# A change to a kernel

A Trainium2 kernel in Tile. Each change is traced through the code before it is run; then its result is given, and at the end why.

## The inputs

From the reference program:

~~~python
D_MODEL = 1024
BATCH = 1
SEQ = 1024
DEPTH = 2
CTX_LEN = 256
GRID_W = 64
HEAD_DIM = 64
NA_HEADS = 6
NA_WIN_ROWS = 8
NA_WIN_COLS = 16
GLA_HEADS = 4
GLA_DK = 32
GLA_DV = 64
GLA_RANK = 16
GLA_GATE_NORM = 16.0
GLA_CHUNK = 64
GQA_Q_HEADS = 6
GQA_KV_HEADS = 2
GQA_REP = GQA_Q_HEADS // GQA_KV_HEADS
Q_BLOCK = 128
ROPE_THETA = 10000.0
ROPE_AXIS_PAIRS = HEAD_DIM // 4
FFN_HIDDEN = ((8 * D_MODEL + 3 * 256 - 1) // (3 * 256)) * 256
NA_W = NA_HEADS * HEAD_DIM
GLA_KW = GLA_HEADS * GLA_DK
GLA_VW = GLA_HEADS * GLA_DV
GQA_QW = GQA_Q_HEADS * HEAD_DIM
GQA_KVW = GQA_KV_HEADS * HEAD_DIM
MIX_W = NA_W + GLA_VW + GQA_QW
IN_WIDTHS = (NA_W, NA_W, NA_W, GLA_KW, GLA_KW, GLA_VW, GLA_VW, 2 * GLA_RANK, GQA_QW, GQA_KVW, GQA_KVW)
IN_COLS = sum(IN_WIDTHS)
IN_SPLITS = [int(s) for s in np.cumsum(IN_WIDTHS)[:-1]]
DEEPNORM_ALPHA = (2.0 * DEPTH) ** 0.25
DEEPNORM_BETA = (8.0 * DEPTH) ** -0.25
LN_EPS = 1e-5
RMS_EPS = 1e-6
kernel_name = 'hybrid_na_gla_gqa_dit_block'
def setup_inputs(seed: int = 0) -> dict:
    key = jax.random.key(seed)
    ks = jax.random.split(key, 20)
    def nrm(k, shape, scale):
        return jax.random.normal(k, shape, jnp.float32) * scale
    L = DEPTH
    return {
        'x': nrm(ks[0], (BATCH, SEQ, D_MODEL), 1.0),
        'c': nrm(ks[1], (BATCH, D_MODEL), 1.0),
        'ctx': nrm(ks[2], (BATCH, CTX_LEN, D_MODEL), 1.0),
        'c_ctx': nrm(ks[3], (D_MODEL,), 1.0),
        'w_ada': nrm(ks[4], (L, D_MODEL, 6 * D_MODEL), 0.5 * D_MODEL ** -0.5),
        'b_ada': nrm(ks[5], (L, 6 * D_MODEL), 0.02),
        'w_in': nrm(ks[6], (L, D_MODEL, IN_COLS), D_MODEL ** -0.5),
        'na_rpb': nrm(ks[7], (L, NA_HEADS, 2 * NA_WIN_ROWS - 1, 2 * NA_WIN_COLS - 1), 0.1),
        'gla_wa2': nrm(ks[8], (L, 2, GLA_RANK, GLA_KW), GLA_RANK ** -0.5),
        'gla_ba': nrm(ks[9], (L, 2, GLA_KW), 0.02),
        'gla_norm_w': 1.0 + nrm(ks[10], (L, GLA_DV), 0.05),
        'gqa_qnorm_w': 1.0 + nrm(ks[11], (L, HEAD_DIM), 0.05),
        'gqa_knorm_w': 1.0 + nrm(ks[12], (L, HEAD_DIM), 0.05),
        'w_out': nrm(ks[13], (L, MIX_W, D_MODEL), DEEPNORM_BETA * MIX_W ** -0.5),
        'ln1_g': 1.0 + nrm(ks[14], (L, D_MODEL), 0.05),
        'ln1_b': nrm(ks[15], (L, D_MODEL), 0.02),
        'w_ffn_in': nrm(ks[16], (L, D_MODEL, 2 * FFN_HIDDEN), D_MODEL ** -0.5),
        'w_ffn_out': nrm(ks[17], (L, FFN_HIDDEN, D_MODEL), DEEPNORM_BETA * FFN_HIDDEN ** -0.5),
        'ln2_g': 1.0 + nrm(ks[18], (L, D_MODEL), 0.05),
        'ln2_b': nrm(ks[19], (L, D_MODEL), 0.02),
    }
def setup_inputs(seed=0):
    import zlib
    import numpy as np
    out = dict(_drawn_inputs(seed))
    spreads = {}
    factors = {'ctx': 6.248,
     'c_ctx': 3.201,
     'b_ada': 5.595,
     'na_rpb': 64.0,
     'gla_wa2': 7.341,
     'gla_ba': 35.387,
     'gla_norm_w': 8.0,
     'gqa_qnorm_w': 8.0,
     'gqa_knorm_w': 8.0}
    for name, (base, spread) in spreads.items():
        noise = np.random.default_rng([zlib.crc32(name.encode()), seed]).standard_normal(out[name].shape)
        drawn = base * np.exp(spread * noise) if base else spread * noise
        out[name] = jnp.asarray(drawn.astype(out[name].dtype))
    for name, factor in factors.items():
        out[name] = (out[name] * factor).astype(out[name].dtype)
    return out
~~~

## The kernel

This version passes the check below. Parts that the changes do not touch are left out, as marked.

~~~python
from contextlib import ExitStack
import concourse.bass as bass
import concourse.tile as tile
from concourse import mybir
from concourse._compat import with_exitstack
F32 = mybir.dt.float32
F32R = mybir.dt.float32r
U32 = mybir.dt.uint32
I32 = mybir.dt.int32
AF = mybir.ActivationFunctionType
ALU = mybir.AluOpType
AX = mybir.AxisListType
# ... lines 13 to 15 left out
P = 128
NL = 2
D = 1024
KT = 8
SEQ = 1024
CTX = 256
NT = SEQ + CTX
FF = 2816
NFF = FF // P
ALPHA = (2.0 * NL) ** 0.25
LN_EPS = 1e-5
RMS_EPS = 1e-6
NEG = -3.0e38
FULL = ((0, 512), (512, 512), (1024, 256))
LAT = ((0, 512), (512, 512))
HCH = (2, 2, 3, 3, 3, 3, 3, 3)
NSLOT = 31
LEAD = 2
LN_LO = 3
AFF1, AFF2, AFF3 = "p", "p", "a"
LNC = (512, 512, 512, 512)
GROUPS = ((LAT[0:1], LAT[1:2], ((1024, 256),)), (LAT[0:1], LAT[1:2]))
# ... lines 38 to 47 stand in the diff
    act, dve, pool, pe = nc.scalar, nc.vector, nc.gpsimd, nc.tensor
    const = ctx.enter_context(tc.tile_pool(name="const", bufs=1))
    slots = ctx.enter_context(tc.tile_pool(name="slots", bufs=NSLOT))
    wp = ctx.enter_context(tc.tile_pool(name="wp", bufs=2))
    tmp = ctx.enter_context(tc.tile_pool(name="tmp", bufs=4))
    small = ctx.enter_context(tc.tile_pool(name="small", bufs=4))
    mod_p = ctx.enter_context(tc.tile_pool(name="modp", bufs=1))
    ps_p = ctx.enter_context(tc.tile_pool(name="ps_p", bufs=2, space=PSUM))
    ps_q = ctx.enter_context(tc.tile_pool(name="ps_q", bufs=2, space=PSUM))
    ps_x = ctx.enter_context(tc.tile_pool(name="ps_x", bufs=2, space=PSUM))
    ps_a = ctx.enter_context(tc.tile_pool(name="ps_a", bufs=2, space=PSUM))
# ... lines 59 to 64 stand in the diff
        return tmp.tile([P, 512], F32, tag="t5", name=name)
    def bank_p(name):
        return ps_p.tile([P, 512], F32, tag="p", name=name)
    def bank_q(name):
        return ps_q.tile([P, 512], F32, tag="q", name=name)
    def bank_x(name):
        return ps_x.tile([P, 512], F32, tag="x", name=name)
    def bank_a(name):
        return ps_a.tile([P, 512], F32, tag="a", name=name)
    def f(ap):
        return ap.bitcast(F32)
    cst = const.tile([P, NC_], F32, name="cst")
# ... lines 77 to 88 stand in the diff
    eps_ln = const.tile([P, 1], F32, name="eps_ln")
    dve.memset(eps_ln, LN_EPS)
    eps_rms = const.tile([P, 1], F32, name="eps_rms")
    dve.memset(eps_rms, RMS_EPS)
    one1 = const.tile([P, 1], F32, name="one1")
    dve.memset(one1, 1.0)
    ccr = const.tile([P, KT, 2], F32, name="ccr")
    nc.sync.dma_start(ccr, cc)
    scc = const.tile([P, KT, 32], F32, name="scc")
    dve.memset(scc, 0.0)
    act.activation(scc[:, :, 0:2], ccr, AF.Silu)
    vec = [const.tile([P, NV], F32, name=f"vec{l}") for l in range(NL)]
    for l in range(NL):
        nc.sync.dma_start(vec[l], vecs[l])
    kn8 = [const.tile([P, 1], F32, name=f"kn8{l}") for l in range(NL)]
    for l in range(NL):
# ... lines 105 to 112 left out
    def ada_end(l, streams, ps, sel):
        sb = t512("adasb")
# ... lines 115 to 118 left out
        for i, (part, half) in enumerate(streams):
            c0 = V_BADA + part * KT + half * 4
# ... lines 121 to 125 left out
        ps = bank_p("adaps")
# ... lines 127 to 167 left out
        for _ in range(n):
# ... lines 169 to 171 left out
                raw = apool.tile([P, 512], F32, tag="ada", name="adaw")
# ... lines 173 to 178 left out
    def modvec(l, which, gcol=None, bcol=None, gl=None):
        A = mod_p.tile([P, KT, 2], F32, name=f"mA{l}{which}")
        B = mod_p.tile([P, KT, 2], F32, name=f"mB{l}{which}")
# ... lines 182 to 196 left out
    def modulate(uh, ul, src, kt, l, which, t0, n, lo_eng):
        A, B = mvec[l, which]
# ... lines 199 to 203 left out
    def wunit(src, nk, cols, spare=False):
        raw = wp.tile([P, 1024], F32, tag="raw", name="wraw", bufs=2)
        if spare:
            hi, lo = slot(F32R, "whi2"), slot(F32R, "wlo2")
        else:
            hi = wp.tile([P, 1024], F32R, tag="whi", name="whi")
            lo = wp.tile([P, 1024], F32R, tag="wlo", name="wlo")
        n = nk * cols
        r3 = raw[:, :n].rearrange("p (k c) -> p k c", k=nk)
        nc.sync.dma_start(r3, src.rearrange("(k p) c -> p k c", p=P))
        act.copy(hi[:, :n], raw[:, :n])
        pace["w"] += 1
        (dve if pace["lo"] and pace["w"] % pace["lo"] == 0 else pool).tensor_tensor(
            out=lo[:, :n], in0=raw[:, :n], in1=f(hi[:, :n]), op=ALU.subtract)
        return (hi[:, :n].rearrange("p (k c) -> p k c", k=nk), lo[:, :n].rearrange("p (k c) -> p k c", k=nk))
    def w4(tag, name):
        return wp.tile([P, 1024], F32, tag=tag, name=name)
    def mm3(ps, wh, wl, xh, xl, t0, n, c0, cn, permuted=False, ks=None):
# ... lines 222 to 230 left out
        for k in ks or range(nk):
            a, b = wh[:, k, c0:c0 + cn], wl[:, k, c0:c0 + cn]
            r, q = pick(xh[k]), pick(xl[k])
# ... lines 234 to 236 left out
    pace = {"n": 0, "every": 1, "steps": 2, "w": 0, "lo": 0}
    def dense(src, xh, xl, tcs, evac, cols=P, permuted=False):
        wh, wl = wunit(src, len(xh), cols)
        products(wh, wl, xh, xl, tcs, evac, cols, permuted)
    def dense_by_group(units, xh, xl, groups):
        ws = [wunit(src, len(xh), cols, i >= 2) for i, (src, _, cols, _) in enumerate(units)]
# ... lines 243 to 249 stand in the diff
                pace["n"] += 1
                if pace["n"] % pace["every"] == 0:
                    ada_tick(pace["steps"])
# ... lines 253 to 263 stand in the diff
            dve.tensor_tensor(out=t, in0=y, in1=y, op=ALU.mult)
            dve.scalar_tensor_tensor(out=t, in0=t, scalar=-0.5, in1=v, op0=ALU.mult, op1=ALU.mult)
            dve.scalar_tensor_tensor(out=y, in0=t, scalar=1.5, in1=y, op0=ALU.add, op1=ALU.mult)
        return y
    def fsum(src, n):
        ps = bank_x("fs")
        for kt in range(KT):
            q = kt % 4
            pe.matmul(ps[32 * q:32 * q + 32, :n], lhsT=ones[:, 0:32], rhs=src(kt), start=(kt < 4), stop=(kt >= 4))
        sb = t512("fssb")
        act.copy(sb[:, :n], ps[:, :n])
        return sb
    def affine(eng, t, g, b):
        if eng == "a":
            act.activation(t, t, AF.Identity, scale=g, bias=b)
# ... lines 279 to 284 left out
    def layer_norm(z, t0, n, eps, consume, npool=NPOOL):
        sl = slice(t0, t0 + n)
        nb = n // P
        sb = fsum(lambda kt: z[kt][:, sl], n)
        mps = bank_x("mean")
        pe.matmul(mps[:, :n], lhsT=onesm, rhs=sb[:, :n], start=True, stop=True)
        msb = t512("meansb")
# ... lines 292 to 297 left out
        def sq(kt):
            q = t512("lnsq")
            act.activation(q[:, :n], z[kt][:, sl], AF.Square)
            return q[:, :n]
        sb = fsum(sq, n)
        vps = bank_x("var")
        for b in range(nb):
            pe.matmul(vps[:, b:b + 1], lhsT=sb[:, b * P:(b + 1) * P], rhs=onesm[:, 0:1], start=True, stop=True)
        y = rsqrt_cols(vps[:, :nb], nb, eps)
        rps = bank_x("rstd")
        for b in range(nb):
            pe.matmul(rps[:, b * P:(b + 1) * P], lhsT=y[:, b:b + 1].to_broadcast([P, P]), rhs=ident,
                      start=True, stop=True)
        rsb = t512("rstdsb")
        act.copy(rsb[:, :n], rps[:, :n])
        for kt in range(KT):
            if kt >= KT - npool:
                pool.tensor_tensor(out=z[kt][:, sl], in0=z[kt][:, sl], in1=rsb[:, :n], op=ALU.mult)
# ... lines 316 to 340 stand in the diff
        return ins
    def max_rows(mx, nb, Q2):
        nm = small.tile([P, 20], F32, tag="nm", name="nm", bufs=2)
        dve.tensor_scalar(nm[:, 0:nb].bitcast(F32R), mx, -1.0, None, ALU.mult)
        dve.scalar_tensor_tensor(out=nm[:, nb:2 * nb], in0=mx, scalar=-1.0, in1=nm[:, 0:nb],
                                 op0=ALU.mult, op1=ALU.subtract)
        ps = bank_x("nmT")
        pe.transpose(ps[:2 * nb, :P], nm[:, :2 * nb], ident)
# ... lines 349 to 355 stand in the diff
        return i
    def take(av, fin, c0, n):
        act.copy(fin[:, c0:c0 + n], av[:, :n])
    def finish(l, h, fin, acc, cacc, dst, view):
        nat = 64 * (h % 2)
        w = 256 if cacc is None else 320
        ps = bank_x("sums")
        for q in range(4):
            pe.matmul(ps[32 * q:32 * q + 32, 0:256], lhsT=ones[:, 0:32], rhs=acc[:, 256 * q:256 * q + 256],
                      start=True, stop=True)
        if cacc is not None:
            for q in range(4):
                pe.matmul(ps[32 * q:32 * q + 32, 256:320], lhsT=ones[:, 0:32], rhs=cacc[:, 64 * q:64 * q + 64],
                          start=True, stop=True)
        sb = t512("sumsb")
        act.copy(sb[:, :w], ps[:, :w])
        ri = small.tile([P, 20], F32, tag="ri", name="ri", bufs=2)
# ... lines 373 to 385 stand in the diff
                o, src = view(dst[nat:nat + 64, :], c0 + n * i, n)
                pool.tensor_tensor(out=o, in0=src(fin[rows, c0:c0 + n]), in1=src(fin[rows, c0 + n:c0 + 2 * n]),
                                   op=ALU.mult)
    QUADS = ((0, 512), (512, 512))
    xs = dram.tile([D, NT], F32, name="xs")
    onerow = dram.tile([2, NT], F32, name="onerow")
    one_sb = slot(F32R, "one_sb")
# ... lines 393 to 398 stand in the diff
        ada_now(0, ((1, half), (0, half)))
    modvec(0, 0)
    uh = [slot(F32R, f"uh{k}") for k in range(KT)]
    ul = [slot(F32R, f"ul{k}") for k in range(KT)]
    for (t0, n) in FULL:
        for kt in range(KT):
            xk = t512("xk")
            nc.sync.dma_start(xk[:, :n], xT[kt * P:(kt + 1) * P, t0:t0 + n] if t0 < SEQ else cT[kt * P:(kt + 1) * P, :])
            modulate(uh, ul, xk[:, :n], kt, 0, 0, t0, n, (dve, dve, pool)[kt % 3])
    for l in range(NL):
        last = l == NL - 1
        V = vec[l]
        TOK = LAT if last else FULL
        CT = ((1024, 256),)
        def win(c0, n):
            return w_in[l, :, c0:c0 + n]
        def evac_copy(dst, scale=1.0):
            def ev(ps, t0, n, _):
                if scale == 1.0:
                    act.copy(dst[:, t0:t0 + n], ps[:, :n])
                else:
                    act.activation(dst[:, t0:t0 + n], ps[:, :n], AF.Copy, scale=scale)
            return ev
# ... lines 422 to 425 left out
        units = ((win(1920, 32), ev_lr, 32, NT), (win(1280, P), evac_copy(gk), P, NT),
# ... lines 427 to 461 left out
        def a_mm(p, ga, gb, xk_):
            ps = bank_a("aps")
            rows = slice(64 * p, 64 * p + 64)
# ... lines 465 to 473 left out
        for i, t0, n in xt:
            for e in range(2):
                act.copy(X[i][:, e, :n], gqe[e][:, t0:t0 + n])
        for p, ga, gb in abanks:
            dst, src, n = a_mm(p, ga, gb, gk)
# ... lines 479 to 481 left out
        for lev in range(6):
# ... lines 483 to 493 left out
            pool.tensor_tensor(out=xk4[:, :, 1], in0=k4[:, :, 1], in1=j4[:, :, 1], op=ALU.mult)
            for p, ga, gb in abanks:
                dst, src, n = a_mm(p, ga, gb, xk_)
                dve.copy_predicated(dst, gm[:, lev].unsqueeze(1).to_broadcast([P, n, 64]), src)
            f4, h4, g4, j4 = hv(Fd, NT, w), hv(Hd, NT, w), hv(Gd, NT, w), hv(Jd, NT, w)
            nb = NT // (2 * w)
            def bc(ap):
                return ap.to_broadcast([P, nb, w])
            dve.tensor_tensor(out=g4[:, :, 0], in0=g4[:, :, 0], in1=bc(f4[:, :, 1, w - 1:w]), op=ALU.mult)
            pool.tensor_tensor(out=j4[:, :, 1], in0=j4[:, :, 1], in1=bc(h4[:, :, 0, 0:1]), op=ALU.mult)
            pool.tensor_tensor(out=f4[:, :, 1], in0=f4[:, :, 1], in1=bc(f4[:, :, 0, w - 1:w]), op=ALU.mult)
            pool.tensor_tensor(out=h4[:, :, 0], in0=h4[:, :, 0], in1=bc(h4[:, :, 1, 0:1]), op=ALU.mult)
        def put(i, t0, n, src, scale=1.0):
            hi = spool.tile([P, 512], F32R, tag="hl", name="sphi")
            lo = spool.tile([P, 512], F32R, tag="hl", name="splo")
# ... lines 509 to 516 stand in the diff
            dense(win(384 + i * P, P), uh, ul, FULL, lambda ps, t0, n, _, i=i: put(S_NK + i, t0, n, ps[:, :n], 0.125),
                  permuted=True)
            dense(win(i * P, P), uh, ul, TOK, lambda ps, t0, n, _, i=i: put(S_NQ + i, t0, n, ps[:, :n]), permuted=True)
        Vg = [slots.tile([P, 5, 256], F32, tag="s", name=f"Vg{i}") for i in range(2)]
        for m in range(2):
            vf = slot(F32, "vf")
            dense(win(1408 + m * P, P), uh, ul, FULL, evac_copy(vf))
            for g0, g1 in ((0, 4), (4, 5), (5, 9), (9, 10)):
                pt = bank_a("vt")
                for g in range(g0, g1):
                    pe.transpose(pt[:, (g - g0) * P:(g - g0 + 1) * P], vf[:, g * P:(g + 1) * P], ident)
                i, o = g0 // 5, g0 % 5
                act.copy(Vg[i][:, o:o + g1 - g0, m * P:(m + 1) * P],
                         pt[:, :(g1 - g0) * P].rearrange("p (g c) -> p g c", c=P))
# ... lines 531 to 535 left out
        for e, (src, t_) in enumerate(((Fd, 63), (Hd, 0))):
# ... lines 537 to 543 left out
        for e, src in enumerate((Gd, Jd)):
            kd = slot(F32, "kdt")
            for g0, g1 in ((0, 4), (4, 8), (8, 10)):
                pt = bank_a("kdp")
# ... lines 548 to 553 left out
        for p in range(2):
# ... lines 555 to 558 left out
            for par in range(2):
                for g0, g1 in ((0, 8), (8, 10)):
                    pt = bank_a("inc")
                    for g in range(g0, g1):
                        for e in range(2):
                            for hh in range(2):
                                h, r0 = 2 * p + hh, 64 * e + 32 * hh
# ... lines 566 to 568 left out
                    for e in range(2):
                        d = (par if e == 0 else par - 1)
                        runs = [(g0, g1)]
                        if e == 0 and par == 1:
                            runs = [(0, 7)] if g0 == 0 else [(8, 9), (9, 10)]
                        elif e == 1 and par == 0 and g0 == 0:
                            runs = [(1, 8)]
                        for a0, a1 in runs:
                            b0 = 0 if (e == 0 and par == 1 and a0 == 9) else a0 + d
                            for hh in range(2):
                                r0 = 64 * e + 32 * hh
                                act.copy(St[1 - par][r0:r0 + 32, b0:b0 + a1 - a0, hh * 64:hh * 64 + 64],
                                         pt[r0:r0 + 32, (a0 - g0) * 64:(a1 - g0) * 64].rearrange("p (g c) -> p g c", c=64))
            for i in range(1, NCH - 1):
                for e in range(2):
                    c, nx = order[e][i], order[e][i + 1]
                    d_ = slice(64 * e, 64 * e + 64)
# ... lines 586 to 627 stand in the diff
                for par in range(2):
                    ps = bank_a("ops")
                    first = True
                    for g in range(g0, g0 + ng):
                        c = 2 * g + par
                        pe.matmul(ps[:, (g - g0) * 64:(g - g0 + 1) * 64], lhsT=S[pr][par][:, g, :],
                                  rhs=FH[pr][:, c * 64:c * 64 + 64], start=first, stop=False)
                        first = False
                    for g in range(g0, g0 + ng):
                        for hh in range(2):
                            h = 2 * pr + hh
                            pe.matmul(ps[64 * hh:64 * hh + 64, (g - g0) * 64:(g - g0 + 1) * 64],
                                      lhsT=vg(g)[64 * par:64 * par + 64, h * 64:(h + 1) * 64],
                                      rhs=A[pr][64 * par:64 * par + 64, g, hh, :], start=False,
# ... lines 642 to 655 stand in the diff
        heads = {}
        def opens(h):
            return last_b.get(h - AHEAD, first_a.get(h - 1))
        def load_k(i, e, after):
            Kd, K2 = slot(F32R, "Kd"), slot(F32R, "K2")
            for a in range(2):
                gate(nc.sync.dma_start(f(Kd[64 * a:64 * a + 64, :]), sp[l][i][0][64 * e:64 * e + 64, :]), after)
            gate(nc.sync.dma_start(f(K2[0:64, :]), sp[l][i][1][64 * e:64 * e + 64, :]), after)
            nc.sync.dma_start(f(K2[64:66, :]), onerow)
            return Kd, K2
        def load_q(i, e, after):
            Qs, Q2 = slot(F32R, "Qs"), slot(F32R, "Q2")
            for a in range(2):
                gate(nc.sync.dma_start(f(Qs[64 * a:64 * a + 64, :NQ]), sp[l][i][a][64 * e:64 * e + 64, :NQ]), after)
            gate(nc.sync.dma_start(f(Q2[0:64, :NQ]), sp[l][i][0][64 * e:64 * e + 64, :NQ]), after)
            return Qs, Q2
        def na_load(h):
            pr, e = divmod(h, 2)
# ... lines 674 to 679 stand in the diff
            BT = slot(F32, "BT")
            gate(nc.sync.dma_start(B[:, 0:896], nbias[l, h, 0]), after)
            gate(nc.sync.dma_start(BT[:, :896], nbias[l, h, 1]), after)
            heads[h] = (Kd, K2, Qs, Q2, BT, B)
        def na_a(h):
            Kd, K2, Qs, Q2, BT, B = heads[h]
            mx = small.tile([P, 10], F32, tag="mx", name="mx", bufs=2)
# ... lines 687 to 693 stand in the diff
                    dve.tensor_reduce(out=mx[:, j:j + 1], in_=sc_[:, :256], axis=AX.X, op=ALU.max)
                    yield
                    continue
                dve.tensor_reduce(out=mc[:, j:j + 1], in_=sc_[:, :256], axis=AX.X, op=ALU.max)
                g0, g1 = max(0, j - 1), min(7, j + 1) + 1
                n = (g1 - g0) * P
                sl_ = bank_p("slat")
                pe.matmul(sl_[:, :n], lhsT=q2, rhs=Kd[:, g0 * P:g1 * P], start=True, stop=True)
                b0 = 384 if j == 0 else (640 if j == 7 else 0)
                dve.tensor_tensor_reduce(out=sl_[:, :n], in0=sl_[:, :n], in1=B[:, b0:b0 + n], scale=1.0,
                                         scalar=mc[:, j:j + 1], op0=ALU.add, op1=ALU.max, accum_out=mx[:, j:j + 1])
                yield
            max_rows(mx[:, :NBQ], NBQ, Q2)
# ... lines 707 to 711 left out
        def na_b(h):
            pr, e = divmod(h, 2)
            o = o_na[pr]
            Kd, K2, Qs, Q2, BT, _ = heads.pop(h)
            av = bank_a("nav")
            acc = w4("wlo", "acc")
            V = lambda kb: Vt[pr][:, kb * P + 64 * e:kb * P + 64 * e + 64]
            pts = []
            for kb in (8, 9):
                pt = w4("whi", "ptc").rearrange("p (a b) -> p a b", a=2)
# ... lines 722 to 743 left out
            for g in order:
# ... lines 745 to 748 left out
                pt = tmp.tile([P, 512], F32, tag="t5", name="ptl")
# ... lines 750 to 768 left out
            fin = slot(F32, "fin")
            take(av, fin, 0, 512)
            cacc = None if last else ctx_q(fin, Kd, K2, Qs, Q2, V)
            finish(l, h, fin, acc, cacc, o, na_view)
        def ctx_q(fin, Kd, K2, Qs, Q2, V):
            av = bank_a("cav")
            pt = slot(F32, "ptq")[:, :768].rearrange("p (a b) -> p a b", a=3)
            for i, kb in enumerate((8, 9)):
                ps = bank_q("sTc")
                scoresT(ps, 256, Kd, K2, kb * P, Qs, Q2, SEQ)
                act.activation(pt[:, i], ps[:, :256], AF.Exp)
                for e in range(2):
                    pe.matmul(av[64 * e:64 * e + 64, :P], lhsT=V(kb), rhs=pt[:, i, e * P:e * P + P],
                              start=(i == 0), stop=(i == 1))
            pool.tensor_tensor(out=pt[:, 2], in0=pt[:, 0], in1=pt[:, 1], op=ALU.add)
            take(av, fin, SEQ, P)
            return pt[:, 2]
        gkv = {}
# ... lines 787 to 792 stand in the diff
            if h % 2 == 0:
                o_ga.append(slot(F32, "ao"))
            heads[6 + h] = load_q(S_GQ + h // 2, h % 2, after)
        def ga_a(h):
            Qs, Q2 = heads[6 + h]
            Kd, _ = gkv[h // 3]
            m3 = small.tile([P, 10, 3], F32, tag="m3", name="m3", bufs=2)
            if not last:
                dve.memset(m3, NEG)
            for j in range(NBQ):
# ... lines 803 to 809 stand in the diff
                    dve.tensor_reduce(out=m3[:, j, i:i + 1], in_=ps[:, :n], axis=AX.X, op=ALU.max)
                yield
            mx = small.tile([P, 10], F32, tag="mx", name="gmx", bufs=2)
            dve.tensor_reduce(out=mx[:, :NBQ], in_=m3[:, :NBQ], axis=AX.X, op=ALU.max)
            max_rows(mx[:, :NBQ], NBQ, Q2)
        def ga_b(h):
# ... lines 816 to 818 left out
            Qs, Q2 = heads.pop(6 + h)
            av = bank_a("gav")
            acc = w4("wlo", "gacc").rearrange("p (a b) -> p a b", a=2)
            Vk = lambda kb: Vt[3][:, kb * P + 64 * kv:kb * P + 64 * kv + 64]
            prev = None
            def rest(kb, pt, prev):
# ... lines 825 to 831 left out
            for kb in range(10):
                pt = w4(("whi", "raw")[kb % 2], "gpt").rearrange("p (a b) -> p a b", a=2)
# ... lines 834 to 840 left out
                todo = (kb, pt, prev)
                prev = pt
                yield
            rest(*todo)
            fin = slot(F32, "fin")
            take(av, fin, 0, 512)
            cacc = None if last else ctx_q(fin, Kd, K2, Qs, Q2, Vk)
            finish(l, 6 + h, fin, acc.rearrange("p a b -> p (a b)"), cacc, o,
                   lambda o_, q0, n: (o_[:, q0:q0 + n], lambda t: t))
        def load(i):
            if i < 12:
                (na_load if i < 6 else ga_load)(i if i < 6 else i - 6)
        def stage_a(i):
# ... lines 854 to 883 stand in the diff
            o = (o_na + o_gl + o_ga)[i]
            a, b = slot(F32R, "oh"), slot(F32R, "ol")
            act.copy(a[:, :NQ], o[:, :NQ])
            e1.tensor_tensor(out=b[:, :NQ], in0=o[:, :NQ], in1=f(a[:, :NQ]), op=ALU.subtract)
            oh_all[i], ol_all[i] = a, b
        for i in range(12):
            for k in SPLITS.get(i, ()):
                split_o(k, act, pool)
            live = [stage_b(i)] + ([stage_a(i + LEAD)] if i + LEAD < 12 else [])
            n = 0
            while live:
                live = [g for g in live if next(g, 0) is None]
                n += 1
                if n == LOADAT:
                    load(i + LEAD + 1)
# ... lines 899 to 913 left out
        def ev_res(g, m):
            def ev(ps, t0, n, c):
                s = 0 if t0 < SEQ else 1
                zz = z[m + c][:, t0:t0 + n]
                dve.scalar_tensor_tensor(out=zz, in0=ps[:, :n], scalar=g[:, m + c, s:s + 1], in1=zz,
                                         op0=ALU.mult, op1=ALU.add)
# ... lines 920 to 938 left out
        def hidden_units(i, a_, b_):
# ... lines 940 to 942 left out
            def ev_h(ps, t0, n, _):
                sl = slice(t0, t0 + n)
# ... lines 945 to 956 left out
        for nh in HCH:
            hs = [(slot(F32R, "hh"), slot(F32R, "hl")) for _ in range(nh)]
            hh, hl = [h_[0] for h_ in hs], [h_[1] for h_ in hs]
            if i0:
                pace["lo"] = 0
            if i0 + nh < NFF:
                units = [u for i in range(nh) for u in hidden_units(i0 + i, *hs[i])] if i0 == 0 else []
# ... lines 964 to 974 left out
        if not last:
            ada_flush()
            modvec(l + 1, 0, V_L2G, V_L2B, l)
            uh, ul = u2h, u2l
        pace["lo"] = LN_LO
        for grp in GROUPS2[l]:
# ... lines 981 to 984 left out
            for (t0, n) in pieces(grp, LNC[2 * l + 1]):
                def consume2(kt, sl, t0=t0, n=n):
# ... lines 987 to 990 left out
                    if last:
                        nc.sync.dma_start(out[kt * P:(kt + 1) * P, sl], z[kt][:, sl])
                    elif t0 < SEQ:
                        nc.sync.dma_start(xs[kt * P:(kt + 1) * P, sl], z[kt][:, sl])
                layer_norm(z, t0, n, LN_EPS, consume2, NP3 if last else NPOOL)
def constants():
    import numpy as np
    cst = np.zeros((P, NC_), np.float32)
    cst[:, C_ID:C_ID + P] = np.eye(P, dtype=np.float32)
    rot = np.zeros((P, P), np.float32)
    for h in range(2):
        for i in range(16):
            b = 64 * h
            rot[b + 16 + i, b + i] = -1.0
            rot[b + i, b + 16 + i] = 1.0
# ... lines 1006 to 1015 stand in the diff
        cst[:, C_HEAD + e] = (np.arange(P) // 32) % 2 == e
    gm = np.zeros((P, 6, 64), np.float32)
    for lev in range(6):
        s, t = i[:, None], np.arange(64)[None, :]
        gm[:, lev] = ((s >> (lev + 1)) == (t >> (lev + 1))) & (((s >> lev) & 1) != ((t >> lev) & 1))
    t = np.arange(SEQ)
    inv = (10000.0 ** (-np.arange(16, dtype=np.float32) / 16)).astype(np.float32)
    ar = (t // 64).astype(np.float32)[:, None] * inv
    ac = (t % 64).astype(np.float32)[:, None] * inv
    ang = np.concatenate([ar, ar, ac, ac], axis=-1)
    cs = np.stack([np.tile(np.cos(ang).T, (2, 1)), np.tile(np.sin(ang).T, (2, 1))]).astype(np.float32)
    return cst, cs, gm
def bias_index():
    import numpy as np
    r, rr = np.arange(16)[:, None, None, None], np.arange(16)[None, None, :, None]
# ... lines 1031 to 1033 left out
    for v, blks in enumerate((blocks, blocksT)):
        for i, (j, g) in enumerate(blks):
            c = 8 * j + np.arange(8)[None, :, None, None]
            k = 8 * g + np.arange(8)[None, None, None, :]
            rs, cs = np.clip(r - 4, 0, 8), np.clip(c - 8, 0, 48)
# ... lines 1039 to 1042 left out
def kernel(x, c, ctx, c_ctx, w_ada, b_ada, w_in, na_rpb, gla_wa2, gla_ba, gla_norm_w, gqa_qnorm_w, gqa_knorm_w,
# ... lines 1044 to 1052 left out
    cst, ropes, gm = constants()
# ... lines 1054 to 1067 left out
    arrays, args = {}, []
    for name, a in ins.items():
        a = np.ascontiguousarray(a)
        arrays[f"in_{name}_dram"] = a
        args.append(nc.dram_tensor(f"in_{name}_dram", a.shape, _mybir.dt.from_np(a.dtype), kind="ExternalInput").ap())
    args.append(nc.dram_tensor("out_0_dram", (D, SEQ), F32, kind="ExternalOutput").ap())
# ... lines 1074 to 1077 left out
~~~

## The check

Each version is built for the chip and then run in the instruction-level simulator with its race detector on. The run must end, and the outputs must be finite and agree with the reference within bounds. A version can fail by a data race, a semaphore race, a deadlock, NaN or inf, wrong values, a read of memory that it has not written, or a refusal by the build. The simulator fills memory that was never written with NaN and refuses most reads of bytes that still belong to an earlier tile. Tile gives a tile its slot at its first write; tiles of one tag take their slots in the order in which the code first writes them, while other ready work may be reordered; a deadlock over slots is found when the kernel is built. The race detector takes semaphore waits and drains, with what follows from them, as order. Queue order serves between TensorE's matmuls and transposes, except in the row-tile case below; on another engine it does not order a compute instruction's write after an earlier compute instruction's read, whatever the distance. It also counts as data races, when nothing orders them, two engines on one PSUM bank and 32-partition quadrant, reads included; two matmuls from different row tiles of one tiling mode into one bank and quadrant; and two Pool instructions in which different Q7 cores both read or both write the same 16 partitions, the cores being counted from each operand's start partition. A wait on an engine's compute instruction covers its earlier compute instructions. Most reads of SBUF or PSUM bytes last written under another tensor's name are refused, padding included.

## Change 1, to the kernel above

~~~diff
--- before.py
+++ after.py
@@ -38,10 +38,14 @@
 GROUPS2 = ((LAT[0:1], LAT[1:2], ((1024, 256),)), (LAT[0:1], LAT[1:2]))
 AHEAD = 3
 LOADAT = 3
+SIDE0 = 3
+STEPS = (2, 1)
+UORD = ((0, 4, 1, 5, 2, 6, 3, 7, 8, 9),) * 2
+NPH = (7, 8)
 NFIRST = 3
 SPLITS = {6: (3,), 7: (4,), 8: (0, 1), 9: (2,), 10: (5,), 11: (6,)}
 V_BADA, V_L1G, V_L1B, V_L2G, V_L2B, V_BA, V_GN, V_QN, V_KN, NV = 0, 48, 56, 64, 72, 80, 82, 83, 84, 85
-C_ID, C_ROT, C_BLK, C_DIAG, C_HEAD, NC_ = 0, 128, 256, 384, 448, 450
+C_ID, C_ROT, C_BLK, C_DIAG, C_HEAD, NC_ = 0, 128, 256, 320, 384, 386
 @with_exitstack
 def body(ctx: ExitStack, tc, xT, cT, w_ada, w_in, nbias, wa2, w_out, w_fi, w_fo, vecs, cc, consts, ropes, gmask, out):
     nc = tc.nc
@@ -59,6 +63,8 @@
     spool = ctx.enter_context(tc.tile_pool(name="spool", bufs=3))
     apool = ctx.enter_context(tc.tile_pool(name="apool", bufs=2))
     dram = ctx.enter_context(tc.tile_pool(name="dram", bufs=1, space=DRAM))
+    D1 = D3 = D4 = nc.scalar; D2 = D5 = nc.sync
+    D6 = D7 = D8 = D9 = D10 = nc.sync
     def slot(dt=F32, name="sl"):
         return slots.tile([P, NT], dt, tag="s", name=name)
     def t512(name="t5"):
@@ -77,12 +83,11 @@
     nc.sync.dma_start(cst, consts)
     ident = cst[:, C_ID:C_ID + P]
     rotm = cst[:, C_ROT:C_ROT + P]
-    blk1 = cst[:, C_BLK:C_BLK + P]
     diag2 = cst[:, C_DIAG:C_DIAG + 64]
     gmf = const.tile([P, 6, 64], F32, name="gm")
     nc.sync.dma_start(gmf, gmask)
     gm = gmf.bitcast(U32)
-    ones = const.tile([P, P], F32, name="ones")
+    ones = const.tile([P, 32], F32, name="ones")
     dve.memset(ones, 1.0)
     onesm = const.tile([P, P], F32, name="onesm")
     dve.memset(onesm, 1.0 / (32.0 * D))
@@ -243,7 +248,15 @@
         for tcs in groups:
             for (wh, wl), (_, evac, cols, until) in zip(ws, units):
                 products(wh, wl, xh, xl, [t for t in tcs if t[0] < until], evac, cols, False)
-    def products(wh, wl, xh, xl, tcs, evac, cols, permuted):
+    def run(g):
+        for _ in g:
+            pass
+    def products(*args):
+        run(products_g(*args))
+    def dense_g(src, xh, xl, tcs, evac, cols=P, permuted=False):
+        wh, wl = wunit(src, len(xh), cols)
+        yield from products_g(wh, wl, xh, xl, tcs, evac, cols, permuted)
+    def products_g(wh, wl, xh, xl, tcs, evac, cols, permuted):
         for c0 in range(0, cols, P):
             cn = min(P, cols - c0)
             for (t0, n) in tcs:
@@ -253,11 +266,12 @@
                 ps = (bank_p, bank_q)[pace["n"] % 2]("mmps")
                 mm3(ps, wh, wl, xh, xl, t0, n, c0, cn, permuted)
                 evac(ps, t0, n, c0 // P)
-    def rsqrt_cols(src, n, eps):
+                yield
+    def rsqrt_cols(src, n, eps, rows=P):
         v = small.tile([P, 20], F32, tag="rq_v", name="rq_v", bufs=2)
         y = small.tile([P, 20], F32, tag="rq_y", name="rq_y", bufs=2)
         t = small.tile([P, 20], F32, tag="rq_t", name="rq_t", bufs=2)
-        v, y, t = v[:, :n], y[:, :n], t[:, :n]
+        v, y, t = v[:rows, :n], y[:rows, :n], t[:rows, :n]
         dve.tensor_scalar(v, src, eps, None, ALU.add)
         dve.tensor_scalar(y.bitcast(I32), v.bitcast(I32), -0.5, 1597463007.0, ALU.mult, ALU.add)
         for _ in range(3):
@@ -316,25 +330,25 @@
             else:
                 dve.tensor_tensor(out=z[kt][:, sl], in0=z[kt][:, sl], in1=rps[:, :n], op=ALU.mult)
             consume(kt, sl)
-    def rms_cols(src, tcs):
+    def rtile():
+        return apool.tile([P, 512], F32, tag="ada", name="rr")
+    def rms_bcast(sq, t0, n, rd, dst):
+        m = n // 2
+        w = m // 16
         ps = bank_x("msq")
-        nb = 0
-        for (t0, n) in tcs:
-            sq = t512("sq")
-            act.activation(sq[:, :n], src[:, t0:t0 + n], AF.Square)
-            for b in range(n // P):
-                pe.matmul(ps[:, 2 * nb:2 * nb + 2], lhsT=sq[:, b * P:(b + 1) * P], rhs=blk1[:, 0:P:64],
-                          start=True, stop=True)
-                nb += 1
-        return rsqrt_cols(ps[:, :2 * nb], 2 * nb, RMS_EPS)
-    def rms_rows(y, b0, n):
-        ps = bank_x("rmsr")
-        for b in range(n // P):
-            for e in range(2):
-                c = 2 * (b0 + b) + e
-                pe.matmul(ps[64 * e:64 * e + 64, b * P:(b + 1) * P], lhsT=y[:, c:c + 1].to_broadcast([P, 64]),
-                          rhs=ident, start=True, stop=True)
-        return ps
+        for q in range(4):
+            e, hf = divmod(q, 2)
+            pe.matmul(ps[32 * q:32 * q + 32, :m], lhsT=cst[:, C_BLK + 32 * e:C_BLK + 32 * e + 32],
+                      rhs=sq[:, hf * m:hf * m + m], start=True, stop=True)
+        sb = small.tile([P, 256], F32, tag="msb", name="msb", bufs=1)
+        act.copy(sb[:, :m], ps[:, :m])
+        rs = small.tile([P, 16], F32, tag="rs", name="rs", bufs=2)
+        D1.dma_start(rs[0:64, :w], sb[0:P:32, :m])
+        y = rsqrt_cols(rs[0:64, :w], w, RMS_EPS, 64)
+        D6.dma_start(rd[:, 2 * t0:2 * (t0 + n)], y)
+        for e in range(2):
+            c0 = 2 * t0 + e * n
+            D7.dma_start(dst[64 * e:64 * e + 64], rd[:, c0:c0 + n].to_broadcast([64, n]))
     def gate(ins, after):
         if after is not None:
             tc.add_manual_dep(ins.ins, after.ins.name, NOSYNC, reason="buffers in order of use")
@@ -349,7 +363,7 @@
         sb = small.tile([P, P], F32, tag="nmsb", name="nmsb", bufs=2)
         act.copy(sb[:2 * nb, :], ps[:2 * nb, :P])
         for i in range(2):
-            nc.sync.dma_start(f(Q2[64 + i:65 + i, 0:nb * P]), sb[i * nb:(i + 1) * nb, :])
+            D4.dma_start(f(Q2[64 + i:65 + i, 0:nb * P]), sb[i * nb:(i + 1) * nb, :])
     def scoresT(ps, n, Kd, K2, k0, Qs, Q2, q0):
         i = pe.matmul(ps[:, :n], lhsT=Kd[:, k0:k0 + P], rhs=Qs[:, q0:q0 + n], start=True, stop=False)
         pe.matmul(ps[:, :n], lhsT=K2[0:66, k0:k0 + P], rhs=Q2[0:66, q0:q0 + n], start=False, stop=True)
@@ -373,13 +387,13 @@
         rd = rinv[l][h]
         parts = [(0, 512, 16, 0, 0)] + ([] if cacc is None else [(1024, 128, 4, 256, 16)])
         for c0, n, k, s0, r0 in parts:
-            nc.sync.dma_start(ri[0:64, r0:r0 + k], sb[0:P:32, s0:s0 + 16 * k])
+            D3.dma_start(ri[0:64, r0:r0 + k], sb[0:P:32, s0:s0 + 16 * k])
         nr = w // 16
         dve.reciprocal(ri[0:64, :nr], ri[0:64, :nr])
         for c0, n, k, s0, r0 in parts:
-            nc.sync.dma_start(rd[:, c0:c0 + 2 * n], ri[0:64, r0:r0 + k])
+            D8.dma_start(rd[:, c0:c0 + 2 * n], ri[0:64, r0:r0 + k])
             for i in range(2):
-                nc.sync.dma_start(fin[64 * i:64 * i + 64, c0 + n:c0 + 2 * n],
+                D9.dma_start(fin[64 * i:64 * i + 64, c0 + n:c0 + 2 * n],
                                   rd[:, c0 + n * i:c0 + n * i + n].to_broadcast([64, n]))
             for i in range(2):
                 rows = slice(64 * i, 64 * i + 64)
@@ -393,6 +407,8 @@
     act.activation(one_sb[0:2, :], one1[0:2, :].to_broadcast([2, NT]), AF.Copy)
     nc.sync.dma_start(onerow, f(one_sb[0:2, :]))
     S_NK, S_NQ, S_GQ, S_GK = 0, 3, 6, 9
+    sv = [[dram.tile([P, NT], F32, name=f"sv{l}_{i}") for i in range(4)] for l in range(NL)]
+    srms = [[dram.tile([1, 2 * NT], F32, name=f"rr{l}_{i}") for i in range(10)] for l in range(NL)]
     rinv = [[dram.tile([1, NT], F32, name=f"ri{l}_{i}") for i in range(12)] for l in range(NL)]
     sp = [[dram.tile([2, P, NT], F32, name=f"sp{l}_{i}") for i in range(10)] for l in range(NL)]
     for half in range(2):
@@ -509,8 +525,8 @@
             act.activation(hi[:, :n], src, AF.Copy, scale=scale)
             dve.scalar_tensor_tensor(out=lo[:, :n], in0=src, scalar=scale, in1=f(hi[:, :n]),
                                      op0=ALU.mult, op1=ALU.subtract)
-            nc.sync.dma_start(sp[l][i][0][:, t0:t0 + n], f(hi[:, :n]))
-            nc.sync.dma_start(sp[l][i][1][:, t0:t0 + n], f(lo[:, :n]))
+            D5.dma_start(sp[l][i][0][:, t0:t0 + n], f(hi[:, :n]))
+            D10.dma_start(sp[l][i][1][:, t0:t0 + n], f(lo[:, :n]))
         if l == 0:
             ada_later(0, (2, 4, 3, 5))
         for i in range(3):
@@ -586,42 +602,57 @@
                     cur = St[nx % 2][d_, nx // 2, :]
                     dve.scalar_tensor_tensor(out=cur, in0=St[c % 2][d_, c // 2, :], scalar=tot[p][d_, c:c + 1], in1=cur,
                                              op0=ALU.mult, op1=ALU.add)
-        gg = [slot(F32, f"gg{i}") for i in range(2)]
-        for i in range(2):
-            dense(win(1664 + i * P, P), uh, ul, TOK,
-                  lambda ps, t0, n, _, i=i: act.activation(gg[i][:, t0:t0 + n], ps[:, :n], AF.Silu))
         cosT = slot(F32, "cosT")
         sinT = slot(F32, "sinT")
         nc.sync.dma_start(cosT[:, :SEQ], ropes[0])
         nc.sync.dma_start(sinT[:, :SEQ], ropes[1])
         def norm_rope(i, wcol):
+            unit = []
             def ev(ps, t0, n, _):
-                src, sq = t512("gsrc"), t512("gsq")
-                act.activation(src[:, :n], ps[:, :n], AF.Copy, scale=wcol)
+                if not unit:
+                    unit.append(slot(F32, "gsrc"))
+                src = unit[0][:, t0:t0 + n]
+                rr = rtile()[:, :n]
+                sq = t512("gsq")
+                act.activation(src, ps[:, :n], AF.Copy, scale=wcol)
                 act.activation(sq[:, :n], ps[:, :n], AF.Square)
-                ms = bank_x("msq")
-                for b in range(n // P):
-                    pe.matmul(ms[:, 2 * b:2 * b + 2], lhsT=sq[:, b * P:(b + 1) * P], rhs=blk1[:, 0:P:64],
-                              start=True, stop=True)
-                y = rsqrt_cols(ms[:, :2 * (n // P)], 2 * (n // P), RMS_EPS)
+                rms_bcast(sq, t0, n, srms[l][i], rr)
                 if t0 < SEQ:
                     sl = slice(t0, t0 + n)
                     rp = bank_x("rot")
-                    pe.matmul(rp[:, :n], lhsT=rotm, rhs=src[:, :n], start=True, stop=True)
+                    pe.matmul(rp[:, :n], lhsT=rotm, rhs=src, start=True, stop=True)
                     r2 = t512("rt2")
                     dve.tensor_tensor(out=r2[:, :n], in0=rp[:, :n], in1=sinT[:, sl], op=ALU.mult)
-                    pool.tensor_tensor(out=src[:, :n], in0=src[:, :n], in1=cosT[:, sl], op=ALU.mult)
-                    dve.tensor_tensor(out=src[:, :n], in0=src[:, :n], in1=r2[:, :n], op=ALU.add)
-                rr = rms_rows(y, 0, n)
-                dve.tensor_tensor(out=src[:, :n], in0=src[:, :n], in1=rr[:, :n], op=ALU.mult)
-                put(i, t0, n, src[:, :n])
+                    pool.tensor_tensor(out=src, in0=src, in1=cosT[:, sl], op=ALU.mult)
+                    dve.tensor_tensor(out=src, in0=src, in1=r2[:, :n], op=ALU.add)
+                pool.tensor_tensor(out=src, in0=src, in1=rr, op=ALU.mult)
+                put(i, t0, n, src)
             return ev
-        dense(win(2336, P), uh, ul, FULL, norm_rope(S_GK, kn8[l][:, 0:1]))
+        def v_unit(i):
+            def ev(ps, t0, n, _):
+                vf, vt = t512("vraw"), spool.tile([P, 512], F32, tag="hl", name="vt")
+                act.copy(vf[:, :n], ps[:, :n])
+                pt = bank_a("nvt")
+                for b in range(0, n, P):
+                    pe.transpose(pt[:, b:b + P], vf[:, b:b + P], ident)
+                act.copy(vt[:, :n], pt[:, :n])
+                D2.dma_start(sv[l][i][:, t0:t0 + n], vt[:, :n])
+            return dense_g(win(768 + i * P if i < 3 else 2464, P), uh, ul, FULL, ev, permuted=(i < 3))
+        gqa_units = [dense_g(win(2336, P), uh, ul, FULL, norm_rope(S_GK, kn8[l][:, 0:1]))]
         for i in range(3):
-            dense(win(1952 + i * P, P), uh, ul, TOK, norm_rope(S_GQ + i, V[:, V_QN:V_QN + 1]))
+            gqa_units.append(dense_g(win(1952 + i * P, P), uh, ul, TOK, norm_rope(S_GQ + i, V[:, V_QN:V_QN + 1])))
+        v_units = [v_unit(i) for i in range(4)]
+        def gate_unit(i):
+            def ev(ps, t0, n, _):
+                g = t512("gate")
+                act.activation(g[:, :n], ps[:, :n], AF.Silu)
+                o = o_gl[i][:, t0:t0 + n]
+                pool.tensor_tensor(out=o, in0=o, in1=g[:, :n], op=ALU.mult)
+            return dense_g(win(1664 + i * P, P), uh, ul, TOK, ev)
+        units = [(gqa_units + v_units + [gate_unit(0), gate_unit(1)])[i] for i in UORD[l]]
         o_gl = []
         tokg = [(0, 8, 0, 512)] + ([] if last else [(8, 2, 1024, 128)])
-        for pr in range(2):
+        def gla_out(pr):
             O = slot(F32, "gO")
             o_gl.append(O)
             for (g0, ng, t0, _) in tokg:
@@ -642,14 +673,18 @@
                                       stop=(g == g0 + ng - 1))
                     act.copy(O[:, g0 * P:(g0 + ng) * P].rearrange("p (g c t) -> p g c t", c=2, t=64)[:, :, par, :],
                              ps[:, :ng * 64].rearrange("p (g t) -> p g t", t=64))
+                    yield
         def gla_norm(pr):
             O = o_gl[pr]
             for (t0, n) in TOK:
                 sl = slice(t0, t0 + n)
-                rr = rms_rows(rms_cols(O, ((t0, n),)), 0, n)
-                dve.scalar_tensor_tensor(out=O[:, sl], in0=O[:, sl], scalar=V[:, V_GN:V_GN + 1], in1=rr[:, :n],
+                sq = t512("osq")
+                act.activation(sq[:, :n], O[:, sl], AF.Square)
+                rr = rtile()[:, :n]
+                rms_bcast(sq, t0, n, srms[l][pr], rr)
+                dve.scalar_tensor_tensor(out=O[:, sl], in0=O[:, sl], scalar=V[:, V_GN:V_GN + 1], in1=rr,
                                          op0=ALU.mult, op1=ALU.mult)
-                pool.tensor_tensor(out=O[:, sl], in0=O[:, sl], in1=gg[pr][:, sl], op=ALU.mult)
+                yield
         NBQ = NQ // P
         o_na, o_ga, Vt = [], [], {}
         first_a, first_b, last_b = {}, {}, {}
@@ -674,6 +709,8 @@
             after = opens(h)
             if e == 0:
                 o_na.append(slot(F32, "no"))
+                Vt[pr] = slot(F32, "Vt")
+                gate(nc.sync.dma_start(Vt[pr], sv[l][pr]), after)
             Kd, K2 = load_k(S_NK + pr, e, after)
             Qs, Q2 = load_q(S_NQ + pr, e, after)
             B = w4("raw", "B")
@@ -687,7 +724,7 @@
             mc = small.tile([P, 8], F32, tag="mc", name="mc", bufs=2)
             for j in range(NBQ):
                 q2 = Qs[:, j * P:(j + 1) * P]
-                sc_ = bank_p("sctx")
+                sc_ = (bank_x if h > 1 else bank_p)("sctx")
                 ins = pe.matmul(sc_[:, :256], lhsT=q2, rhs=Kd[:, SEQ:NT], start=True, stop=True)
                 first_a.setdefault(h, ins)
                 if j >= 8:
@@ -787,6 +824,9 @@
         def ga_load(h):
             kv = h // 3
             after = opens(6 + h)
+            if h == 0:
+                Vt[3] = slot(F32, "Vt")
+                gate(nc.sync.dma_start(Vt[3], sv[l][3]), after)
             if h % 3 == 0:
                 gkv[kv] = load_k(S_GK, kv, after)
             Kd, K2 = gkv[kv]
@@ -803,7 +843,7 @@
                 for i, (c0, n) in enumerate(FULL):
                     if j >= 8 and c0 < SEQ:
                         continue
-                    ps = bank_p("gs")
+                    ps = (bank_x if (3 * j + i) % 4 > 1 else bank_p)("gs")
                     ins = pe.matmul(ps[:, :n], lhsT=Qs[:, j * P:(j + 1) * P], rhs=Kd[:, c0:c0 + n],
                                     start=True, stop=True)
                     first_a.setdefault(6 + h, ins)
@@ -854,30 +894,26 @@
             return na_a(i) if i < 6 else ga_a(i - 6)
         def stage_b(i):
             return na_b(i) if i < 6 else ga_b(i - 6)
-        def v_unit(i):
-            vf = slot(F32, "vraw")
-            dense(win(768 + i * P if i < 3 else 2464, P), uh, ul, FULL, evac_copy(vf), permuted=(i < 3))
-            v_ = slot(F32, f"Vt{i}")
-            for g0, g1 in ((0, 4), (4, 8), (8, 10)):
-                pt = bank_x("nvt")
-                for g in range(g0, g1):
-                    pe.transpose(pt[:, (g - g0) * P:(g - g0 + 1) * P], vf[:, g * P:(g + 1) * P], ident)
-                act.copy(v_[:, g0 * P:g1 * P], pt[:, :(g1 - g0) * P])
-            Vt[i] = v_
-        def run(g):
-            for _ in g:
-                pass
-        v_unit(0)
-        gla_norm(0)
-        load(0)
-        run(stage_a(0))
-        v_unit(1)
-        gla_norm(1)
-        v_unit(2)
-        load(1)
-        run(stage_a(1))
-        load(2)
-        v_unit(3)
+        def outs():
+            for pr in range(2):
+                yield from gla_out(pr)
+            for pr in range(2):
+                yield from gla_norm(pr)
+        def starts():
+            for i in range(LEAD):
+                load(i)
+                yield from stage_a(i)
+            load(LEAD)
+        def weave(main, other, skip, steps):
+            n = 0
+            for u in main:
+                for _ in u:
+                    n += 1
+                    for _ in range(steps if n > skip else 0):
+                        next(other, 0)
+            run(other)
+        weave(units[:NPH[l]], outs(), SIDE0, 1)
+        weave(units[NPH[l]:], starts(), 0, STEPS[l])
         ada_flush()
         oh_all, ol_all = [None] * KT, [None] * KT
         def split_o(i, e0, e1):
@@ -1006,10 +1042,8 @@
             rot[b + 48 + i, b + 32 + i] = -1.0
             rot[b + 32 + i, b + 48 + i] = 1.0
     cst[:, C_ROT:C_ROT + P] = rot
-    blk = np.zeros((P, P), np.float32)
-    blk[:64, :64] = 1.0 / 64.0
-    blk[64:, 64:] = 1.0 / 64.0
-    cst[:, C_BLK:C_BLK + P] = blk
+    for e in range(2):
+        cst[64 * e:64 * e + 64, C_BLK + 32 * e:C_BLK + 32 * e + 32] = 1.0 / 64.0
     i = np.arange(P) % 64
     cst[:, C_DIAG:C_DIAG + 64] = 2.0 * (i[:, None] == np.arange(64)[None, :])
     for e in range(2):
~~~

### Trace

1. The hunks in order.
- Constants: `SIDE0`, `STEPS`, `UORD`, `NPH` are added. `C_DIAG`, `C_HEAD`, `NC_` move to 320, 384, 386.
- `D1`..`D10` alias the ACT and SP DMA queues.
- `blk1` goes, and `ones` shrinks to [P, 32].
- `products` becomes a generator run to its end, with `dense_g` beside it. `rsqrt_cols` gains `rows`.
- `rms_cols`/`rms_rows` become `rms_bcast`: bank x, tags `msb`, `rs`, `ada`, and DRAM `srms`.
- `max_rows` and `finish` change queues, and `put` takes the aliases `D5` and `D10`. DRAM tiles `sv`, `srms` are added.
- `norm_rope`, `v_unit`, `gate_unit`, `gla_out`, `gla_norm` are rewritten, and `gg` goes.
- `na_load` and `ga_load` fetch `Vt`. `na_a` and `ga_a` spread scores over banks p and x.
- Two `weave` calls replace the straight sequence. `constants()` fills a narrower block matrix.

2. Constant columns. Identity is 0–127, rot 128–255, BLK 256–319, DIAG 320–383, HEAD 384–385, total 386. The fill for e=1 writes rows 64–127, columns 288–319. DIAG is written after it at 320–383, with no overlap. `fsum` and `finish` use `ones[:, 0:32]`, which the new width holds exactly.

3. `rms_bcast`, n=512: m=256, w=16. For q=0..3, (e, hf) is (0,0), (0,1), (1,0), (1,1). Each matmul has K=128, M=32 and writes rows 32q..32q+31, columns 0–255. Does one `start=True` clear another's result? The Trainium skill's PSUM page limits the clear to the bank and the quadrants written, and it clears bits, not data. The four use four quadrants and the same full row span, so neither an accumulation clash nor a row-tile clash exists. `act.copy` reads all 128 written rows.

4. Flattening. `sb[0:P:32, :m]` has 4×256 = 1024 values, and `rs[0:64, :16]` also takes 1024. The order is e=0 tokens 0–511, then e=1. `rd[:, 2*t0:2*(t0+n)]` holds 1024, and `c0 = 2*t0 + e*n` picks each head. The last chunk, t0=1024, n=256, has m=128, w=8 and writes 2048–2559 of 2560. `rsqrt_cols` gets 64 rows and at most 16 of its 20 columns. Every value read has a writer under the same name, and the broadcast covers both 64-row halves of `rr`.

5. DRAM ownership. `srms[l][0]` and `[1]` serve `gla_norm`; 6..9 serve `norm_rope`; ten exist. Chunks occupy disjoint ranges. Write then broadcast read passes through one Tile-managed DRAM tile, so Tile supplies the completion wait. The Trainium skill's DMA page says two DMAs are ordered only by that semaphore, so the queue alias itself does not matter.

6. V by DRAM. Old: `v_[:, g*P+c]` is block g transposed. New: `pt[:, b:b+P]` is transposed block b of the chunk, stored at `t0+b`, the same layout. FULL covers 512+512+256 = 1280 columns, so the read of all of `sv` meets written bytes. Is each unit complete before its load? `UORD` is gk, v0, q0, v1, q1, v2, q2, v3, gate0, gate1. v0–v2 end in the first weave; load(0) and load(2) come in the second. `Vt[3]` is loaded at load(6), after both. The source precedes the read each time.

7. First weave, layer 0: 7 units of 3 chunks, 21 steps, 18 after `SIDE0`. `outs` yields 4+4 for `gla_out` and 3+3 for the norms, 14, and `run(other)` guards the rest. Layer 1 has 21 steps against 4+4. So `o_gl` is normalised before either gate unit multiplies it. `o_gl` is bound after the closures are built but before any generator starts.

8. Slots of tag `s` in the first weave: can 31 run out for good? Let X be what was live when `gg`, `cosT`, `sinT` were taken; the passing code then reached X+4. New: `cosT`, `sinT`, one `gsrc`, `gO` of pair 0, again X+4. The next `gsrc` needs only the earlier one's reads, which do not depend on a later slot. The second `gO` follows all of pair 0's matmuls, which release that pair's `S` and `A`. No cycle appears.

9. Second weave, layer 0: 9 steps, two advances each, 18. `stage_a(0)` yields 10 times, so load(1) falls on advance 11, inside the gate0/gate1 stretch. Live: `uh`/`ul` 16, `gO` 2, `no` 1, `Vt` 1, head 0's Kd, K2, Qs, Q2, BT 5 = 25. Load(1) makes 30 ≤ 31. Load(2) needs the 21st advance, after the units, when `uh`/`ul` are free. Layer 1 makes only four advances during its gate units. This fits.

10. Other shared tags. `raw` has two buffers; `B` takes one while a `wunit` uses the other, and load(1)'s `B` follows the end of `stage_a(0)`. `hl`, three buffers: `vt` takes one and `put` two, each freed by its own DMA. `t5`: the tiles of an `ev` end within that call. `ada`, two buffers, is shared by `rr` and `adaw`; the tick's body is left out, but `rr` is written and consumed in one `ev` call or one step of `gla_norm`, with no `ada` write between.

11. PSUM. `msq` and `rot` use bank x in succession, `nvt` and `ops` bank a. `ops` is copied before its yield, so no interleaved generator finds it half open. `na_a` and `ga_a` read each score bank before yielding. Pool's new products read only SBUF (`src`, `rr`, `o`, `g`), legal for it, and all start at partition 0, so each core keeps its own rows.

12. Space in bytes per partition. Slots 158720, wp 24576, tmp 8192, apool 4096, spool 6144: 201728. Visible small tags are about 3360 with `msb` 1024 and `rs` 128; visible constants about 5508. That is 210596 of about 212992, with modulation vectors and left-out tiles to add. The change adds 1152 and removes 256+384, a net 512. The total cannot be formed from printed lines; nothing shown exceeds it.

13. Forecast: no printed line yields a race, a stale read or a cycle. The riskiest access is the broadcast of `rd` into `rr`, closed by the 1024-for-1024 layout and Tile's wait on `srms`. What remains is the narrow SBUF margin and the unseen ada tick sharing `ada`. A pass is expected.

Verdict before the run: it passes the check (chance of passing: 77 in 100).

### Result

The version passed the check.

## Why change 1 passed

A near version deadlocked:

~~~text
DeadlockException: Deadlock detected!
Tile gsrc_18565 (needed by I-18568, InstActivation from kernel.py::612) is waiting for a slot of tag 's' of pool 'slots' (bufs=31); all of that tag's slots are held by BT_18089, BT_18523, K2_18078, K2_18512, Kd_18077, Kd_18511, Q2_18084, Q2_18518, Qs_18083, Qs_18517, Vt_18075, cosT_17272, gO_17392, gO_17587, oh_5872, oh_6151, oh_6425, oh_6429, oh_6702, oh_6970, oh_7147, oh_7358, ol_5873, ol_6152, ol_6426, ol_6430, ol_6703, ol_6971, ol_7148, ol_7359, sinT_17273.
Tile mmps_18776 (needed by I-18777, InstMatmult from kernel.py::234) is waiting for a slot of tag 'q' of pool 'ps_q' (bufs=2); all of that tag's slots are held by mmps_18540, mmps_18694.
[cut]
~~~

From that version to this one (the hunks that bear on the fault; 11 others are left out):

~~~diff
--- before.py
+++ after.py
@@ -40,4 +40,7 @@
 LOADAT = 3
 SIDE0 = 3
+STEPS = (2, 1)
+UORD = ((0, 4, 1, 5, 2, 6, 3, 7, 8, 9),) * 2
+NPH = (7, 8)
 NFIRST = 3
 SPLITS = {6: (3,), 7: (4,), 8: (0, 1), 9: (2,), 10: (5,), 11: (6,)}
@@ -595,8 +603,4 @@
                     dve.scalar_tensor_tensor(out=cur, in0=St[c % 2][d_, c // 2, :], scalar=tot[p][d_, c:c + 1], in1=cur,
                                              op0=ALU.mult, op1=ALU.add)
-        gg = [slot(F32, f"gg{i}") for i in range(2)]
-        units = [dense_g(win(1664 + i * P, P), uh, ul, TOK,
-                         lambda ps, t0, n, _, i=i: act.activation(gg[i][:, t0:t0 + n], ps[:, :n], AF.Silu))
-                 for i in range(2)]
         cosT = slot(F32, "cosT")
         sinT = slot(F32, "sinT")
@@ -607,6 +611,7 @@
             def ev(ps, t0, n, _):
                 if not unit:
-                    unit.extend((slot(F32, "gsrc"), slot(F32, "grms")))
-                src, rr = [u[:, t0:t0 + n] for u in unit]
+                    unit.append(slot(F32, "gsrc"))
+                src = unit[0][:, t0:t0 + n]
+                rr = rtile()[:, :n]
                 sq = t512("gsq")
                 act.activation(src, ps[:, :n], AF.Copy, scale=wcol)
@@ -638,5 +643,12 @@
             gqa_units.append(dense_g(win(1952 + i * P, P), uh, ul, TOK, norm_rope(S_GQ + i, V[:, V_QN:V_QN + 1])))
         v_units = [v_unit(i) for i in range(4)]
-        units += [g for pair in zip(gqa_units, v_units) for g in pair]
+        def gate_unit(i):
+            def ev(ps, t0, n, _):
+                g = t512("gate")
+                act.activation(g[:, :n], ps[:, :n], AF.Silu)
+                o = o_gl[i][:, t0:t0 + n]
+                pool.tensor_tensor(out=o, in0=o, in1=g[:, :n], op=ALU.mult)
+            return dense_g(win(1664 + i * P, P), uh, ul, TOK, ev)
+        units = [(gqa_units + v_units + [gate_unit(0), gate_unit(1)])[i] for i in UORD[l]]
         o_gl = []
         tokg = [(0, 8, 0, 512)] + ([] if last else [(8, 2, 1024, 128)])
@@ -884,22 +895,24 @@
         def stage_b(i):
             return na_b(i) if i < 6 else ga_b(i - 6)
-        def side():
+        def outs():
             for pr in range(2):
                 yield from gla_out(pr)
             for pr in range(2):
                 yield from gla_norm(pr)
-            load(0)
-            yield from stage_a(0)
-            load(1)
-            yield from stage_a(1)
-            load(2)
-        other = side()
-        n = 0
-        for u in units:
-            for _ in u:
-                n += 1
-                if n > SIDE0:
-                    next(other, 0)
-        run(other)
+        def starts():
+            for i in range(LEAD):
+                load(i)
+                yield from stage_a(i)
+            load(LEAD)
+        def weave(main, other, skip, steps):
+            n = 0
+            for u in main:
+                for _ in u:
+                    n += 1
+                    for _ in range(steps if n > skip else 0):
+                        next(other, 0)
+            run(other)
+        weave(units[:NPH[l]], outs(), SIDE0, 1)
+        weave(units[NPH[l]:], starts(), 0, STEPS[l])
         ada_flush()
         oh_all, ol_all = [None] * KT, [None] * KT
~~~

The place most open to failure is tag `s` (31 slots), where head loads overlap the projection units. In layer 1 of the near version `side()` ran `load(0)` and `load(1)` among the units, before the last `norm_rope` unit. Layer 1: after `n > SIDE0`, eight advances go to the GLA outputs and norms and eight to `stage_a(0)`, so advance 17 (n = 20) runs `load(1)`. The units then done are two gates (4 chunks), gk 3, v0 3, q0 2, v1 3, q1 2, v2 3: 20. The next unit, q2, asks for `gsrc`.

The message's holders add up: `oh`/`ol` 16 (likely the modulated inputs under reused names), two heads of five 10, `Vt` 1, `cosT`/`sinT` 2, `gO` 2, total 31. The heads are given back only by `na_b`, written after all units; the inputs only once q2 and v3 have read them, and q2 is the unit that waits for the slot. The `ps_q` wait is likely a consequence, its banks awaiting evacuation.

Here `weave(units[:NPH[l]], outs(), SIDE0, 1)` finishes every `norm_rope` unit before `starts()` loads a head. Only v3 (layer 0) and the gate units remain, and these take no `s` slot. The deciding rule, slots granted at first write in code order, is Tile's and is what the message shows.

On a chip. No chip run of this version is shown, and a pass in the simulator leaves that open.

The trace in hindsight. Step 9 decided it: it places `load(1)` where no later unit needs a `s` slot. Its count is wrong in one item: "`no` 1 ... = 25" and "Load(1) makes 30 ≤ 31". A tile takes its slot at first write, and `no` is first written in `finish`; the near run's holders include no `no`. The right values are 24 and 29, so the margin is two slots. Step 8 rested on left-out lines for X and for the release of `S` and `A`, and step 12 on an unseen remainder; the pass settles that slots and space sufficed. The doubt about the ada tick sharing `ada`, as a question of slots, is settled by the build.

To carry over. When generators interleave buffer loads with units that still allocate from the same tag, find the advance at which each load runs, per layer, and count the first-written tiles there against the slots the remaining units need.
